# A change to a kernel

A Trainium2 kernel in raw Bass. Each change is traced through the code before it is run; then its result is given, and at the end why.

## The inputs

From the reference program:

~~~python
D_MODEL = 1024
BATCH = 1
SEQ = 128
DEPTH = 2
DEC_BATCH = 1
DEC_SEQ = 512
PAST_LEN = 128
GRID_W = 64
N_EVEN = (DEPTH + 1) // 2
N_ODD = DEPTH // 2
NORM_EPS = 1e-6
GDN_HEADS = 4
GDN_DK = 128
GDN_DV = 128
GDN_CONV_W = 5
GDN_CHUNK = 64
HY_CH = 512
HY_ORDER = 2
HY_CONV_W = 3
HY_EMB = 33
HY_BANDS = (HY_EMB - 1) // 2
HY_FILTER_HIDDEN = 64
HY_DECAY_TARGET = 1e-2
HY_SHORT_DECAY_PCT = 0.3
HY_LONG_DECAY_PCT = 1.5
GQA_HEADS = 4
GQA_KV_HEADS = 2
GQA_HEAD_DIM = 128
MLA_HEADS = 4
MLA_Q_RANK = 256
MLA_KV_RANK = 128
MLA_NOPE_DIM = 128
MLA_ROPE_DIM = 64
MLA_V_DIM = 128
ROPE_THETA = 10000.0
Q_BLOCK = 128
GDN_QK_W = GDN_HEADS * GDN_DK
GDN_W = GDN_HEADS * GDN_DV
EVEN_SPLITS = (GDN_QK_W, GDN_QK_W, GDN_W, 2 * GDN_HEADS, 2 * GDN_HEADS, GDN_W, HY_CH, HY_CH, HY_CH, HY_CH)
EVEN_IN = sum(EVEN_SPLITS)
EVEN_MIX = GDN_W + HY_CH
GQA_W = GQA_HEADS * GQA_HEAD_DIM
GQA_KV_W = GQA_KV_HEADS * GQA_HEAD_DIM
MLA_W = MLA_HEADS * MLA_V_DIM
ODD_IN = sum(ODD_SPLITS)
~~~

The reference program's inputs, by name, type and shape:

~~~text
x_prompt: float32 [1, 128, 1024]
x_sample: float32 [1, 512, 1024]
state_gdn_fwd: float32 [1, 1, 4, 128, 128]
state_gdn_bwd: float32 [1, 1, 4, 128, 128]
cache_gqa_k: float32 [1, 1, 128, 2, 128]
cache_gqa_v: float32 [1, 1, 128, 2, 128]
cache_mla_ckv: float32 [1, 1, 128, 128]
cache_mla_kpe: float32 [1, 1, 128, 64]
c: float32 [1, 1024]
c_ctx: float32 [1024]
mod_w: float32 [2, 1024, 3072]
mod_b: float32 [2, 3072]
pre_norm_g: float32 [2, 1024]
post_norm_g: float32 [2, 1024]
even_in_w: float32 [1, 1024, 4112]
gdn_conv_w: float32 [1, 5, 1536]
gdn_a_log: float32 [1, 2, 4]
gdn_dt_bias: float32 [1, 2, 4]
gdn_norm_g: float32 [1, 128]
hyena_conv_w: float32 [1, 3, 1536]
hyena_conv_b: float32 [1, 1536]
hyena_ffn_w1: float32 [1, 33, 64]
hyena_ffn_b1: float32 [1, 64]
hyena_ffn_w2: float32 [1, 64, 64]
hyena_ffn_b2: float32 [1, 64]
hyena_ffn_w3: float32 [1, 64, 2048]
hyena_sin_freq: float32 [1, 2, 64]
hyena_bias: float32 [1, 2, 512]
even_out_w: float32 [1, 1024, 1024]
odd_in_w: float32 [1, 1024, 2496]
gqa_q_norm_g: float32 [1, 128]
gqa_k_norm_g: float32 [1, 128]
mla_q_norm_g: float32 [1, 256]
mla_q_up: float32 [1, 256, 768]
mla_kv_norm_g: float32 [1, 128]
mla_kv_up: float32 [1, 128, 1024]
odd_out_w: float32 [1, 1024, 1024]
~~~

## The kernel

This version passes the check below. Parts that the changes do not touch are left out, as marked.

~~~python
import math
from contextlib import ExitStack
import numpy as np
import concourse.bass as bass
from concourse import mybir
F32 = mybir.dt.float32
I32 = mybir.dt.int32
ALU = mybir.AluOpType
ACT = mybir.ActivationFunctionType
AXX = mybir.AxisListType.X
P = 128
D = 1024
KD = D // P
LS, LP = 512, 128
NT = (LS + LP) // P
TS = LS // P
TP = TS
TOK = LS + LP
H = 4
# ... lines 20 to 25 left out
WC = 256
WSLOTS = 3
ZPAD = TOK + 8
CMW = TOK + 4
# ... lines 30 to 44 left out
def scan_steps():
    fills = [("scan0.a", 2), ("scan0.b", 4)]
    for i in range(1, NT):
        fills += [("scan%d.a" % i, 6), col(SCANNED[i]), row(SCANNED[i + 1]), ("scan%d.b" % i, 4 if i < NT - 1 else 2)]
    return fills
SEVEN = (1, 2, 3, 4)
SPEC_PAIRS = [("spec%d" % n, 2) for n in range(10)]
FILLS = [("film", 2), ("vectors", 2), ("film2", 2), row((0, 0)),
         ("filt0", 2 * NT), col((0, 0)), row((0, 1)), row((0, 2)), ("filt1", 2 * NT)] \
    + SPEC_PAIRS[0:2] + [col((0, 1)), col((0, 2)), row((0, 3))] + SPEC_PAIRS[2:3] + [col((0, 3)), row((0, 4))] \
    + SPEC_PAIRS[3:5] + [col((0, 4)), row((0, 5))] + SPEC_PAIRS[5:6] + [col((0, 5)), row((0, 6))] \
    + SPEC_PAIRS[6:8] + [col((0, 6)), row((0, 7))] + SPEC_PAIRS[8:9] + [col((0, 7))] + SPEC_PAIRS[9:10] \
    + [("hT0", 2 * NT)] + with_two("hv0", 0) + [("ab", 2)] + with_two("hv1", 2, 7) + [("tr_ab", 2)] + with_two("hx10", 4, 7) + [("tr_hv", NT)] \
    + [("hx11", 7), ("hx20", 7)] \
    + [("tr_hx", NT), ("fft0", 10), ("hx21", 3), ("hg0", 3), ("fft0_back", 5), ("fft1", 10), ("hg1", 3),
       ("in_q0", 3), ("fft1_back", 5), ("in_q1", 3), ("in_k0", 7), ("cumsum", 1), ("tr_q", NT), ("in_k1", 7), ("in_v0", 7), ("tr_k", NT),
         ("keys01", 4), ("in_v1", 3), ("in_z1", 3),
         ("keys2", 2), ("inv0", CHAINS[0]), ("inv0_0", 3 * CHAINS[0]), ("keys3", 2),
         ("inv0_1", 3 * CHAINS[0]), ("keys4", 2), ("inv0_2", 2 * CHAINS[0]), ("tr_v", NT), ("in_z0", 3),
         row(SCANNED[0]), ("inv1", CHAINS[1]), ("inv1_0", 3 * CHAINS[1]), ("inv1_1", 3 * CHAINS[1]), ("inv1_2", 2 * CHAINS[1]),
         col(SCANNED[0]), row(SCANNED[1])] + scan_steps() + [
         col(SCANNED[-1]), ("tr_o0", 1), ("out0.0", 4), ("tr_o", NT - 1), ("out0.1", 4), ("out0.2", 4), ("hT1.0", 2),
# ... lines 67 to 74 stand in the diff
         ("sample", 4), ("sample", 5), ("sample", 6), ("prompt", 4), ("sample", 7)]
FIRST_LATENT = 5
OUT_ORDER = [TP, 0, 1, 2, 3]
def fill_starts(fills):
    start, at = {}, 0
    for name, n in fills:
        start[name] = at
        at += n
    return start
def scan_fill(start, step, k):
    if k < 6:
        return start["scan%d.a" % step] + k - (4 if step == 0 else 0)
    return start["scan%d.b" % step] + k - (8 if step == NT - 1 else 6)
def unit_fills(start):
    at = start["att"]
    table = [{"s": start["score%d" % u]} if u < 2 else None for u in range(len(UNITS))]
    order = []
    for u in range(len(UNITS)):
        order += [("t", u)] + ([("s", u + 2)] if u + 2 < len(UNITS) else []) + [("p", u)]
    for kind, u in order:
        n = {"s": 5, "t": 5, "p": 1}[kind] if UNITS[u][0] == "sample" else 1
        table[u] = dict(table[u] or {}, **{kind: at})
# ... lines 97 to 99 left out
def inverse_fills(start):
    keys = {0: start["keys01"], 1: start["keys01"] + 2, 2: start["keys2"], 3: start["keys3"], 4: start["keys4"]}
# ... lines 102 to 105 left out
    return groups, keys
# ... lines 107 to 159 left out
def program(nc, a, out, consts):
    start = fill_starts(FILLS)
    ctx = ExitStack()
    with ctx:
# ... lines 164 to 168 left out
        gate_dram = [nc.dram_tensor(f"gate_rows{n}", (2, D), F32, kind="Internal").ap() for n in range(2)]
        decay_dram = nc.dram_tensor("decay_rows", (2 * DECAYS,), F32, kind="Internal").ap()
        ctx.enter_context(nc.allow_non_contiguous_dma("small parameter vectors"))
        hT = sb("hT", [P, KD, TOK])
        mix = sb("mix", [P, 8, TOK])
# ... lines 174 to 197 left out
        phase = sb("phase", [P, 28704])
        def view(at, *shape):
            n = int(np.prod(shape))
            v = phase[:, at:at + n]
            if len(shape) == 1:
                return v
            names = "abcd"[:len(shape)]
            return v.rearrange(f"p ({' '.join(names)}) -> p {' '.join(names)}",
                               **{k: s for k, s in zip(names, shape)})
        x = xreg[:, 0:NT * D].rearrange("p (t d) -> p t d", t=NT)
# ... lines 208 to 218 left out
        sqs = pflat[:, 0:D]
        sqs_l = [mflat[:, 0:D], sqs]
        window = mflat[:, 0:NT * 512].rearrange("p (t n) -> p t n", t=NT)
        w3 = mflat[:, 2560:2560 + 2048].rearrange("p (o s c) -> p o s c", o=2, s=2)
        pos_rows, skip_rows = view(18944, TOK), view(19584, 1024)
        rows = view(26120, 256)
        abw, ab_parts = view(26120, KD, 32), view(26640, TOK)
        film_w = view(26376, 264)
        h2, turns, turns_f = view(26640, TOK), view(27280, TOK), view(27920, TOK)
# ... lines 228 to 231 left out
        HALF = TOK // 2
# ... lines 233 to 242 left out
        qT, kT = view(7680, H, TOK), view(10240, H, TOK)
# ... lines 244 to 251 left out
        kd = view(27408, 2, 512)
        xs = xreg[:, :]
        hflat = hT[:, :, :].rearrange("p k n -> p (k n)")
        dec = [xs[:, n:n + 1024].rearrange("p (d n) -> p d n", d=2) for n in (0, 1024)]
        def two(ap):
            return ap.rearrange("p (d n) -> p d n", d=2)
        Tinv = [two(view(n, 1024)) for n in (0, 1024)] + [two(hflat[:, n:n + 1024]) for n in (0, 1024, 2048)]
        Xl = [two(mflat[:, n:n + 512]) for n in (0, 512)] + [two(hflat[:, n:n + 512]) for n in (3072, 3584, 4096)]
        wall = wring[:, :, :, :].rearrange("p s k c -> p (s k c)")
        LT = [two(wall[:, n:n + 1024]) for n in (0, 1024, 2048, 3072)] + [two(xs[:, 4128:5152])]
        TH = [H * len(g) for g in GROUPS]
        small = [view(5120, 960), pflat]
        decay_rows = view(27408, 2, P)
        near = [m[:, 0:BASE * n].rearrange("p (h c) -> p h c", h=n) for m, n in zip(small, TH)]
        base = [[m[:, at:at + BASE * n].rearrange("p (h c) -> p h c", h=n) for at in (192, 192 + BASE * n)]
                for m, n in zip(small, TH)]
        bases = [m[:, 192:192 + 2 * BASE * n].rearrange("p (h c) -> p h c", h=2 * n) for m, n in zip(small, TH)]
        part = [[m[:, at:at + BASE * n].rearrange("p (h c) -> p h c", h=n) for at in (576, 768)] for m, n in zip(small, TH)]
        strip = [m[:, 576:576 + 2 * BASE * n].rearrange("p (h c) -> p h c", h=n) for m, n in zip(small, TH)]
        def spread(n, e):
            v = xs[:, 2048 + 192 * e:2240 + 192 * e] if e < 10 else view(27408 + 192 * (e - 10), 192)
            return v[:, 0:BASE * TH[n]].rearrange("p (h c) -> p h c", h=TH[n])
        gm0 = [two(xs[:, n:n + 1024]) for n in (2048, 3072)]
        rr, vn, S, Sp = dec[0], dec[1], gm0[0], gm0[1]
        y_l = [view(7680, NT, D), view(0, NT, D)]
        gb_l = [view(12800, 2, D), view(17152, 2, D)]
        xn = view(23040, NT, D)
        ztm, v_all = view(0, NT, 5, WC), view(6400, NT + 1, WC)
        rope, g_rows = view(7936, TS, 384), view(9472, 3, P)
        q_up, kv_up = view(9856, 2, 768), view(11392, 1024)
        c_k, c_ckv, c_kpe = view(12416, 2 * P), view(12672, P), view(12800, 2 * ROPE)
        oq, ok = view(13056, H, TOK), view(15616, 2, TOK + P)
# ... lines 284 to 290 stand in the diff
        wsum_half = [[view(12928 + 2048 * s + 512 * n, 4, P) for n in range(4)] for s in range(2)]
        out_mixed = [view(19200 + 1024 * n, 4, 2 * P) for n in range(4)]
        out_wsum = [view(13056 + 1024 * n, 4, WC) for n in range(4)]
        out_raw = view(7936, TS, 2 * WC)
        first, second, third = [view(27136 + 512 * n, 512) for n in range(3)]
        prob = [view(0, H, 640), view(2560, H, 640)]
        probT = [view(7936, NT, 512), view(10496, NT, 512)]
        GE, BE, CS, EG, NEG, TOT, KDF, GL, T0, T1, T3 = range(11)
        bank_full = [sem(f"bank_full{b}") for b in range(BANKS)]
        bank_free = [sem(f"bank_free{b}") for b in range(BANKS)]
        w_landed = [sem(f"w_landed{s}") for s in range(WSLOTS + 3)]
        dve_step = sem("dve_step")
        act_step = sem("act_step")
        pool_step = sem("pool_step")
        rows_in = sem("rows_in")
        film_in = sem("film_in")
        film2_in = sem("film2_in")
        film_col = sem("film_col")
        ident_in = sem("ident_in")
        cond_in = sem("cond_in")
        window_in = sem("window_in")
        tap_in = sem("tap_in")
# ... lines 313 to 319 left out
        odd_in = sem("odd_in")
# ... lines 321 to 415 left out
        def bank(f):
            return ps[:, f % BANKS, :]
        def wait_full(eng, f):
            eng.wait_ge(bank_full[f % BANKS], f // BANKS + 1)
        def wait_free(eng, f):
            if f >= BANKS:
                eng.wait_ge(bank_free[f % BANKS], f // BANKS)
        def wait_drained(eng, f):
            eng.wait_ge(bank_free[f % BANKS], f // BANKS + 1)
        def full(f):
            return bank_full[f % BANKS]
        def free(f):
            return bank_free[f % BANKS]
# ... lines 429 to 447 left out
        def toks(t):
            return slice(t * P, t * P + P)
# ... lines 450 to 509 left out
        def _(sp):
# ... lines 511 to 557 left out
            for n, t in enumerate(OUT_ORDER):
                sp.wait_ge(x_ready, NT + n + 1)
                dst = out["y_sample"][0, toks(t), :] if t < TS else out["y_prompt"][0]
                sp.dma_start(dst, x[:, t, :]).then_inc(y_stored, 16)
            sp.wait_ge(y_stored, 16 * NT)
        @block.gpsimd
        def _(pool):
# ... lines 565 to 599 left out
            def inverse_roots(dst, src, n, ready):
                chained(nc.gpsimd.tensor_scalar(src, src, 1.0 / n, EPS, ALU.mult, ALU.add))
                nc.gpsimd.tensor_tensor(dst, src, eps[:, 2:3].broadcast_to([P, src.shape[1]]), ALU.pow)\
                    .then_inc(ready, 1)
            for t in range(NT):
                pool.wait_ge(sq_ready, t + 1)
                inverse_roots(stat[:, 1, t:t + 1], stat[:, 0, t:t + 1], D, rstd_ready)
# ... lines 607 to 647 left out
            pool.dma_start(gb_l[0], gate_dram[0].unsqueeze(0).broadcast_to([P, 2, D])).then_inc(gate_in[0], 16)
# ... lines 649 to 654 left out
            for n, t in enumerate(NORM_ORDER):
                pool.wait_ge(ysq_ready, n + 1)
                inverse_roots(yst[:, 1, t:t + 1], yst[:, 0, t:t + 1], D, yrstd_ready)
                pool.wait_ge(sq_ready, NT + n + 1)
                inverse_roots(stat[:, 1, t:t + 1], stat[:, 0, t:t + 1], D, rstd_ready)
            pool.wait_ge(x_ready, NT)
            pool.dma_start(v_all[:, NT, :], a["cache_gqa_v"][0, 0].rearrange("t h d -> t (h d)")).then_inc(odd_in, 16)
            pool.dma_start(rope, consts["k_rope"].rearrange("(t p) n -> p t n", p=P)).then_inc(odd_in, 16)
            for n, nm in enumerate(("gqa_q_norm_g", "gqa_k_norm_g", "mla_kv_norm_g")):
                pool.dma_start(g_rows[:, n, :], a[nm].broadcast_to([P, P])).then_inc(odd_in, 16)
            pool.dma_start(q_up, a["mla_q_up"][0].rearrange("(k p) n -> p k n", p=P)).then_inc(odd_in, 16)
            pool.dma_start(kv_up, a["mla_kv_up"][0]).then_inc(odd_in, 16)
            pool.dma_start(c_k, a["cache_gqa_k"][0, 0].rearrange("t h d -> t (h d)")).then_inc(odd_in, 16)
            pool.dma_start(c_ckv, a["cache_mla_ckv"][0, 0]).then_inc(odd_in, 16)
            pool.dma_start(c_kpe.rearrange("p (r c) -> p r c", r=2),
                           a["cache_mla_kpe"][0, 0].unsqueeze(1).broadcast_to([P, 2, ROPE])).then_inc(odd_in, 16)
            wait_full(pool, st_f[5][7])
            nc.gpsimd.memset(qpT, 0.0).then_inc(wide_zero, 1)
            pool.wait_ge(onorm_ready, NT)
            wait_drained(pool, in_f[5][NT - 1])
            pool.dma_start(out["new_gqa_k"][0, 0].rearrange("t h d -> t (h d)"), ztm[:, TP, 2, :]).then_inc(stored, 16)
            pool.dma_start(out["new_gqa_v"][0, 0].rearrange("t h d -> t (h d)"), v_all[:, TP, :]).then_inc(stored, 16)
            pool.dma_start(out["new_mla_ckv"][0, 0], ztm[:, TP, 4, 0:RKV]).then_inc(stored, 16)
            pool.dma_start(out["new_mla_kpe"][0, 0], ztm[:, TP, 4, RKV:RKV + ROPE]).then_inc(stored, 16)
            pool.wait_ge(stored, 96)
            pool.wait_ge(gate_out[1], 32)
            wait_full(pool, start["v_up"] + NT)
            pool.dma_start(gb_l[1], gate_dram[1].unsqueeze(0).broadcast_to([P, 2, D])).then_inc(gate_in[1], 16)
            wait_full(pool, units[FIRST_LATENT - 1]["s"])
            for f in st_f[OUT_PAIR][6:8]:
                wait_chunk(pool, chunk_of[f])
            B11, B12, B21, B22 = chunk_halves(OUT_PAIR)
            T1, T2, T3, T4 = out_wsum
            nc.gpsimd.tensor_tensor(T3, B22, B12, ALU.subtract).then_inc(out_wsum_ready, 1)
            nc.gpsimd.tensor_tensor(T1, B12, B11, ALU.subtract).then_inc(out_wsum_ready, 1)
            pool.wait_ge(out_wsum_ready, 2)
            nc.gpsimd.tensor_tensor(T2, B22, T1, ALU.subtract).then_inc(out_wsum_ready, 1)
            pool.wait_ge(out_wsum_ready, 3)
            nc.gpsimd.tensor_tensor(T4, B21, T2, ALU.subtract).then_inc(out_wsum_ready, 1)
            for n, t in enumerate(OUT_ORDER):
                pool.wait_ge(ysum_ready, n + 1)
                inverse_roots(yst[:, 1, t:t + 1], yst[:, 0, t:t + 1], D, yrstd_ready)
        @block.scalar
        def _(act):
            steps = [0]
            def chained(ins):
                steps[0] += 1
                ins.then_inc(act_step, 1)
                act.wait_ge(act_step, steps[0])
            def square_x(layer, t):
                n = NORM_ORDER.index(t) if layer == 1 else t
                if layer == 0:
# ... lines 707 to 717 left out
            act.dma_start(pos_rows[0:33, LS:TOK], consts["k_pos_p"]).then_inc(film_in, 16)
# ... lines 719 to 724 left out
            def take_film(layer):
                act.wait_ge(col_ready, layer + 1)
                for n, (c0, c1) in enumerate(((0, LS), (LS, TOK))):
# ... lines 728 to 737 left out
            def take_modulation_rows(which):
# ... lines 739 to 745 left out
                nc.scalar.activation(rows_at[which], bank(f)[:, 0:WC], ACT.Copy).then_inc(free(f), 1)
# ... lines 747 to 758 left out
            nc.scalar.activation(vec1[:, :], bank(f)[:, 0:99], ACT.Copy).then_inc(free(f), 1)
            wait_full(act, f + 1)
            nc.scalar.activation(vec2[:, :], bank(f + 1)[:, 0:108], ACT.Copy).then_inc(free(f + 1), 1)
# ... lines 762 to 769 left out
            def take_even(f, dst):
                wait_full(act, f)
                nc.scalar.activation(dst, bank(f), ACT.Copy).then_inc(free(f), 1)
            def scale_x(t):
                act.wait_ge(rstd_ready, t + 1)
                nc.scalar.activation(x[:, t, :], x[:, t, :], ACT.Copy, scale=stat[:, 1, t:t + 1])\
# ... lines 776 to 799 left out
            def modulate_x(layer, places):
                for n in places:
# ... lines 802 to 806 left out
                    for k in range(4):
                        c = 0 if t < TS else 1
                        ins = nc.scalar.activation(hT[:, k, toks(t)], bank(f)[:, k * P:k * P + P],
# ... lines 810 to 813 left out
            def take_gates(f, m0):
# ... lines 815 to 818 left out
                nc.scalar.activation(mix[:, m0:m0 + 2, LS:TOK],
                                     bank(f + 2)[:, 0:2 * P].rearrange("p (m n) -> p m n", m=2), ACT.Silu)\
                    .then_inc(free(f + 2), 1)
            def take_rows(f, n, pair=()):
# ... lines 823 to 828 left out
                for m in range(2):
                    wait_full(act, f + m)
                    nc.scalar.activation(pad[:, m, 2:2 + LS], bank(f + m), ACT.Copy).then_inc(free(f + m), 1)
                wait_full(act, f + 2)
                nc.scalar.activation(pad[:, :, LS + 6:LS + 6 + LP],
                                     bank(f + 2)[:, 0:2 * P].rearrange("p (m n) -> p m n", m=2), ACT.Copy)\
# ... lines 835 to 837 left out
            def take_turned(f0, dst):
                for t in range(NT):
                    wait_full(act, f0 + t)
                    nc.scalar.activation(dst[:, t, :], bank(f0 + t), ACT.Copy).then_inc(free(f0 + t), 1)
            def copy_even_first(f, temps, before):
# ... lines 843 to 845 left out
                nc.scalar.activation(temps[0], bank(f)[:, 0:HALF], ACT.Copy).then_inc(free(f), 1)
            for n in range(5):
# ... lines 848 to 853 left out
                if n == 0:
                    for g, at in enumerate((slice(0, LS), slice(LS, TOK))):
                        f = start["ab"] + g
                        wait_full(act, f)
                        nc.scalar.activation(ab_parts[:, at], bank(f)[:, 0:at.stop - at.start], ACT.Copy)\
# ... lines 859 to 861 left out
            for o in range(2):
                for n, dst in enumerate((YP[:, 0, :], Ydiff[:, 0, :], YQ[:, 0, :], Ydiff[:, 2, :])):
                    take_even(start[f"fft{o}"] + 2 * n, dst)
# ... lines 865 to 874 left out
            def silu_rows(dst, src, n):
                for m in range(4):
                    act.wait_ge(conv_ready, n + m + 1)
                    if dst is src:
                        nc.scalar.activation(dst[:, m, :], src[:, m, :], ACT.Silu).then_inc(cm_ready, 1)
                    else:
                        nc.scalar.activation(dst[:, m, 0:LS], src[:, m, 0:LS], ACT.Silu)
                        nc.scalar.activation(dst[:, m, LS:TOK], src[:, m, CMP:CMP + LP], ACT.Silu).then_inc(cm_ready, 1)
# ... lines 883 to 894 left out
            def square_turned(f0, sums, dst=None):
                for t in range(NT):
                    f = f0 + t
                    wait_full(act, f)
                    if dst is not None:
# ... lines 900 to 904 left out
                    if dst is not None:
                        ins.then_inc(ss_ready, 1)
                        ins = nc.scalar.activation(dst[:, t, :], bank(f), ACT.Copy)
# ... lines 908 to 947 left out
            for n, g in enumerate(inv_groups):
                chains, nch = g["chains"], len(g["chains"])
                for m, (t, d) in enumerate(chains):
                    f = g["T1"] + m
                    wait_full(act, f)
                    nc.scalar.activation(Tinv[t][:, d, :], bank(f), ACT.Copy).then_inc(free(f), 1)
# ... lines 954 to 958 left out
                for l in range(len(LEVELS) - 1):
                    for m, (t, d) in enumerate(chains):
                        f = g["levels"][l] + 2 * nch + m
                        wait_full(act, f)
                        nc.scalar.activation(Uinv[:, 2 * t + d, :], bank(f), ACT.Copy).then_inc(free(f), 1)
# ... lines 964 to 966 left out
                for m, (t, d) in enumerate(chains):
# ... lines 968 to 970 left out
                    nc.scalar.activation(halves(Uinv[rows_d, 2 * t + d, :], 64)[:, :, 0, 1 - d, :],
                                         bank(f)[rows_d, 0:256].rearrange("p (h c) -> p h c", h=H), ACT.Copy)\
                        .then_inc(free(f), 1)
                if n == 0:
                    for t in range(NT):
                        f = start["tr_v"] + t
                        wait_full(act, f)
                        for h in range(H):
                            ins = nc.scalar.activation(v_tm[:, t, h * P:h * P + P], bank(f)[:, h * P:h * P + P], ACT.Copy,
# ... lines 980 to 1003 left out
            def take_output(layer, j, t, f):
                y = y_l[layer]
                wait_full(act, f)
                nc.scalar.activation(y[:, t, WC * j:WC * j + WC], bank(f)[:, 0:WC], ACT.Copy).then_inc(free(f), 1)
# ... lines 1008 to 1026 left out
            def take_tm(j, n):
# ... lines 1028 to 1030 left out
                nc.scalar.activation(ztm[:, t, j - (j > 3), 0:w], bank(f)[:, 0:w], ACT.Copy).then_inc(free(f), 1)
            def copy_first(s):
# ... lines 1033 to 1036 left out
                nc.scalar.activation(first[:, 0:w], bank(f)[:, 0:w], ACT.Copy).then_inc(free(f), 1)
            def take_pair(s):
                f = st_f[s][4]
                wait_full(act, f)
                for n, j in enumerate(PAIRS[s]):
                    ins = nc.scalar.activation(token_rows(j)[:, TP, :], bank(f)[:, n * WC:n * WC + WC], ACT.Copy)
                ins.then_inc(free(f), 1)
            def take_gate_pair(s):
# ... lines 1045 to 1047 left out
                nc.scalar.activation(mix[:, m0:m0 + 2, LS:TOK],
# ... lines 1049 to 1081 left out
            take_pair(0)
            take_modulation_rows(LAST[2])
            for f in st_f[0][4:8]:
                wait_drained(act, f)
            for t in range(2):
                square_columns(t, range(6))
            copy_first(1)
            for t in range(2, NT):
                square_columns(t, range(6))
            inverse_norms([(0, 6, P)])
            take_pair(1)
            take_modulation_rows(LAST[3])
            for n in range(NT):
                take_tm(5, n)
            for f in st_f[1][4:8]:
                wait_drained(act, f)
            wait_drained(act, in_f[5][NT - 1])
            for t in range(NT):
                square_columns(t, (6, 7))
            inverse_norms([(6, 7, P), (7, 8, RQ)])
            for s in range(2, 6):
                copy_first(s)
# ... lines 1104 to 1109 stand in the diff
                    f += 1
                    wait_full(act, f)
                    nc.scalar.activation(ok[:, :, toks(t)], bank(f)[:, 0:2 * P].rearrange("p (h c) -> p h c", h=2),
                                         ACT.Copy)
                    for k in range(2):
                        ins = nc.scalar.activation(mqT[:, k, toks(t)], bank(f)[:, (2 + k) * P:(3 + k) * P], ACT.Copy,
                                                   scale=vec1[:, 97 + k:98 + k])
                    ins.then_inc(free(f), 1)
                    f += 1
                    wait_full(act, f)
                    nc.scalar.activation(ckvT[:, toks(t)], bank(f)[:, 0:P], ACT.Copy)
                    nc.scalar.activation(kpT[:, toks(t)], bank(f)[:, P:2 * P], ACT.Copy).then_inc(free(f), 1)
                else:
                    wait_full(act, f)
                    nc.scalar.activation(ok[:, :, toks(t)], bank(f)[:, 0:2 * P].rearrange("p (h c) -> p h c", h=2),
                                         ACT.Copy)
                    nc.scalar.activation(ckvT[:, toks(t)], bank(f)[:, 2 * P:3 * P], ACT.Copy)
                    nc.scalar.activation(kpT[:, toks(t)], bank(f)[:, 3 * P:4 * P], ACT.Copy)\
                        .then_inc(free(f), 1)
            def exponentials(u):
                kind, h = UNITS[u]
                scale = (P if h < 4 else P + ROPE) ** -0.5
                f = units[u]["s"]
                if u >= 2:
                    wait_full(act, units[u - 2]["t"] + (4 if UNITS[u - 2][0] == "sample" else 0))
                for g in range(4):
                    act.wait_ge(max_ready, 4 * u + g + 1)
                    keys = slice(LS, 640) if kind == "sample" else slice(0, P)
                    if kind == "sample":
                        nc.scalar.activation(prob[u % 2][:, g, 0:LS], bank(f + 1 + g), ACT.Exp, scale=scale,
                                             bias=nmax[:, u % 2, g:g + 1], accum_out=ssum[:, u % 2, 0, g:g + 1])\
                            .then_inc(free(f + 1 + g), 1)
                    ins = nc.scalar.activation(prob[u % 2][:, g, keys], bank(f)[:, g * P:g * P + P], ACT.Exp,
                                               scale=scale, bias=nmax[:, u % 2, g:g + 1],
                                               accum_out=ssum[:, u % 2, 1, g:g + 1])
                ins.then_inc(free(f), 1)
            for t in range(NT):
                f = start["q_pe"] + t
# ... lines 1148 to 1153 stand in the diff
                nc.scalar.activation(qnT[:, h, 0:LS], bank(f), ACT.Copy).then_inc(free(f), 1)
            f = start["q_nope"] + H
            wait_full(act, f)
# ... lines 1157 to 1171 stand in the diff
                wait_full(act, f)
                half = rope_rows(t)
                act.wait_ge(wide_zero, 1)
                nc.scalar.activation(qpT[half, :, toks(t)], bank(f)[half, :].rearrange("p (h c) -> p h c", h=H),
                                     ACT.Copy).then_inc(free(f), 1)
            def take_probT(u):
                kind, h = UNITS[u]
                for k in range(5 if kind == "sample" else 1):
                    f = units[u]["t"] + k
                    wait_full(act, f)
                    nc.scalar.activation(probT[u % 2][:, k, :], bank(f), ACT.Copy).then_inc(free(f), 1)
            for u in range(len(UNITS)):
                take_probT(u)
                if u + 2 < len(UNITS):
                    exponentials(u + 2)
            squares = [0]
            def square_part(y, t, j):
                if squares[0]:
                    act.wait_ge(ypart_ready, squares[0])
                nc.scalar.activation(sqs[:, 0:WC], y, ACT.Square, accum_out=stat[:, 0, 4 * t + j:4 * t + j + 1])\
                    .then_inc(ypart_ready, 1)
                squares[0] += 1
# ... lines 1194 to 1212 left out
        def _(pe):
            def mm(o, l, r, first=True, last=True):
                return nc.tensor.matmul(o, l, r, start=first, stop=last)
# ... lines 1216 to 1255 left out
            mm(bank(f + 1)[:, 0:LP], film_w[0:33, 0:128], pos_rows[0:33, LS:TOK]).then_inc(full(f + 1), 1)
# ... lines 1257 to 1271 left out
            mm(bank(f + 1)[:, 0:LP], film_w[0:64, 128:256], h2[0:64, LS:TOK]).then_inc(full(f + 1), 1)
# ... lines 1273 to 1277 left out
            for o in range(2):
                for t in range(NT):
                    for s in range(2):
                        f = start[f"filt{o}"] + 2 * t + s
                        wait_free(pe, f)
                        mm(bank(f), h2[:, toks(t)], w3[:, o, s, :]).then_inc(full(f), 1)
# ... lines 1284 to 1325 left out
            def project_cm(f, pair=()):
# ... lines 1327 to 1354 left out
                for m in range(2):
                    for k in range(KD):
                        ins = mm(bank(f + 2)[:, m * P:m * P + P], w[:, k, m * P:m * P + P], hT[:, k, LS:TOK],
# ... lines 1358 to 1397 left out
            def turn4(f, src):
                wait_free(pe, f)
                for h in range(H):
                    ins = nc.tensor.transpose(bank(f)[:, h * P:h * P + P], src(h), idn)
                ins.then_inc(full(f), 1)
# ... lines 1403 to 1405 left out
            def turn_hyena(n):
                pe.wait_ge(conv_ready, 4 * n + 4)
                for t in range(NT):
                    turn4(tr_hy[n] + t, lambda m: cm[:, n, m, parity_cols(t)])
            def gather_ab():
                pe.wait_ge(ab_in, 48)
                for n, at in enumerate((slice(0, LS), slice(LS, TOK))):
# ... lines 1413 to 1419 left out
            def turn_ab():
                for n, tiles in enumerate((range(TS), (TP,))):
# ... lines 1422 to 1424 left out
                    for t in tiles:
                        ins = nc.tensor.transpose(bank(f)[:, t % TS * P:t % TS * P + P], ab_parts[:, toks(t)], idn)
# ... lines 1427 to 1436 left out
            for o in range(2):
# ... lines 1438 to 1461 left out
                if o == 0:
                    for r in (0, 2, 1, 3):
                        pe.wait_ge(Ysum_ready, 1 + r % 2)
                        wait_free(pe, f)
                        for k, part in enumerate((Yc, Ys)):
                            ins = mm(bank(f), idft[:, k, toks(r)], part[r], k == 0, k == 1)
# ... lines 1468 to 1474 left out
                else:
                    pe.wait_ge(Ysum_ready, 4)
                    for m in range(4):
                        wait_free(pe, f)
                        for r in (0, 2, 1, 3):
                            for k, part in enumerate((Yc, Ys)):
                                ins = mm(bank(f)[:, r:LS:4], part[r][:, m * P:m * P + P], idft[:, k, toks(r)],
# ... lines 1482 to 1493 left out
            def key_products(t):
                for m, other in enumerate((kT, qT)):
                    f = key_f[t] + m
                    wait_free(pe, f)
                    for h in range(H):
                        ins = mm(bank(f)[:, h * P:h * P + P], kT[:, h, toks(t)], other[:, h, toks(t)])
                    ins.then_inc(full(f), 1)
            def turn_cm(f0, src, ready, places):
                pe.wait_ge(cm_ready, ready)
                for t in range(NT):
                    turn4(f0 + t, lambda m: src[:, m, places(t)])
# ... lines 1505 to 1516 left out
            turn_cm(start["tr_q"], qT, 4, toks)
            project_keys(1)
            project_keys(2)
            turn_cm(start["tr_k"], kT, 8, toks)
# ... lines 1521 to 1524 left out
            for g in inv_groups:
# ... lines 1526 to 1530 left out
                for n, (t, d) in enumerate(chains):
                    pe.wait_ge(U1_ready, 2 * t + d + 1)
                    turn4(g["T1"] + n, lambda h: Uinv[:, 2 * t + d, h * P:h * P + P])
                for l, b in enumerate(LEVELS):
# ... lines 1535 to 1587 left out
                    for n, (t, d) in enumerate(chains):
                        wait_drained(pe, fl + nch + n)
                        turn4(fl + 2 * nch + n, lambda h: Tinv[t][:, d, h * P:h * P + P])
# ... lines 1591 to 1599 left out
            for i, s in enumerate(SCAN):
# ... lines 1601 to 1603 left out
                for d in range(2 if i else 0):
# ... lines 1605 to 1609 left out
                    for h in range(H):
                        ins = mm(bank(fs[d])[:, h * P:h * P + P], kT[:, h, toks(tt[d])], St[:, d, h * P:h * P + P])
                    ins.then_inc(full(fs[d]), 1)
                for d in range(2 if i else 0):
                    wait_free(pe, fs[2 + d])
                    for h in range(H):
                        ins = mm(bank(fs[2 + d])[:, h * P:h * P + P], qT[:, h, toks(tt[d])],
# ... lines 1617 to 1646 left out
            def turn_heads(n):
                pe.wait_ge(on_ready, n + 1)
                t = NORM_ORDER[n]
                turn4(tr_o_f[n], lambda h: o_acc[:, t, h * P:h * P + P])
            pick_modulation(SCANNED[-1])
            turn_heads(0)
            def project_out(j, t, f):
# ... lines 1654 to 1656 left out
                for k in range(KD):
                    ins = mm(bank(f)[:, 0:WC], mix[:, k, toks(t)], wchunk(i)[:, k, :], k == 0, k == KD - 1)
                ins.then_inc(full(f), 1)
            def turn_xn(n):
                pe.wait_ge(xn_ready, NT + n + 1)
                t = NORM_ORDER[n]
                for g in range(2):
                    turn4(turned_f[1][2 * n + g], lambda k: xn[:, t, (4 * g + k) * P:(4 * g + k + 1) * P])
            def project_tm(j, n):
# ... lines 1666 to 1673 left out
                for k in range(KD):
                    ins = mm(bank(f)[:, 0:w], hT[:, k, toks(t)], wchunk(i)[:, k, 0:w], k == 0, k == KD - 1)
# ... lines 1676 to 1696 left out
            def seven_products(s):
# ... lines 1698 to 1716 left out
                if s in WIDE:
                    for n, f in enumerate((X2, Z2)):
                        w = wchunk(chunk_of[f])
                        for k in range(KD):
                            ins = mm(bank(R)[:, n * WC:n * WC + WC], tokens[:, k, LS:TOK], w[:, k, :], k == 0,
                                     k == KD - 1)
                else:
                    w = wchunk(chunk_of[Z2])
                    for m in range(2):
                        for k in range(KD):
                            ins = mm(bank(R)[:, m * P:m * P + P], w[:, k, m * P:m * P + P], hT[:, k, LS:TOK],
                                     k == 0, k == KD - 1)
                ins.then_inc(full(R), 1)
                half_product(s, V2, A22, T4)
                half_product(s, X2, A12, B21)
                half_product(s, Z2, S4, B22)
            for n in range(NT):
                if n == NT - 2:
                    turn_xn(NT - 1)
                project_tm(0, n)
            gather_modulation(LAST[0])
            gather_modulation(LAST[1])
            seven_products(0)
            turn_modulation(LAST[0])
            turn_modulation(LAST[1])
            gather_modulation(LAST[2])
            seven_products(1)
            turn_modulation(LAST[2])
            gather_modulation(LAST[3])
            for n in range(NT):
                project_tm(5, n)
# ... lines 1748 to 1753 stand in the diff
                    pe.wait_ge(onorm_ready, t + 1)
                    turn4(f, lambda h: ztm[:, t, h // 2, (h % 2) * P:(h % 2) * P + P])
                    turn4(f + 1, lambda h: ztm[:, t, 2 + h // 2, (h % 2) * P:(h % 2) * P + P])
                    wait_free(pe, f + 2)
                    nc.tensor.transpose(bank(f + 2)[:, 0:P], ztm[:, t, 4, 0:P], idn)
# ... lines 1759 to 1765 stand in the diff
                    nc.tensor.transpose(bank(f)[:, 2 * P:3 * P], c_ckv, idn)
                    nc.tensor.transpose(bank(f)[:, 3 * P:4 * P], c_kpe, idn).then_inc(full(f), 1)
            def scores(u):
                kind, h0 = UNITS[u]
                f = units[u]["s"]
                def rope_product(o, h, t, keys):
                    half = rope_rows(t)
                    return nc.tensor.matmul(o, qpT[half, h - 4, toks(t)], kpT[half, keys], start=False, stop=True,
                                            tile_position=(half.start, 0))
# ... lines 1775 to 1781 stand in the diff
                    for g in range(4):
                        ins = product(bank(f)[:, g * P:g * P + P], h0, g, toks(NT))
                    ins.then_inc(full(f), 1)
                    if h0 < 4:
                        for g in range(4):
                            wait_free(pe, f + 1 + g)
                            product(bank(f + 1 + g), h0, g, slice(0, LS)).then_inc(full(f + 1 + g), 1)
                    else:
# ... lines 1790 to 1796 stand in the diff
                    wait_free(pe, f)
# ... lines 1798 to 1805 stand in the diff
                wait_free(pe, f)
# ... lines 1807 to 1838 stand in the diff
                wait_free(pe, f)
                mm(bank(f), ckvT[:, toks(t)], kw[:, :, P:2 * P]).then_inc(full(f), 1)
            for t in range(NT):
                f = start["tr_qpe"] + t
                if t < TS:
                    pe.wait_ge(qpe_ready, t + 1)
                else:
                    wait_drained(pe, start["q_pe"] + t)
                wait_free(pe, f)
                for h in range(H):
                    if t % 2:
                        src = qflat[:, WC * t + (h - 1) * ROPE:WC * t + (h + 1) * ROPE]
                        ins = nc.tensor.transpose(bank(f)[:, h * P:h * P + P], src, idn)
                    else:
                        ins = nc.tensor.transpose(bank(f)[0:ROPE, h * P:h * P + P], qpe[:, t, h * ROPE:(h + 1) * ROPE],
                                                  idn)
                ins.then_inc(full(f), 1)
            def turn_probabilities(u):
                kind, h0 = UNITS[u]
                f = units[u]["t"]
                pe.wait_ge(prob_ready, 4 * u + 4)
                n = 5 if kind == "sample" else 1
                for k in range(n):
                    turn4(f + k, lambda g: prob[u % 2][:, g, k * P:k * P + P])
            def values(u):
                kind, h0 = UNITS[u]
# ... lines 1865 to 1870 left out
                if kind == "sample":
                    for k in range(5):
                        ins = mm(bank(f), vals(h0, k if k < TS else NT), probT[u % 2][:, k, :], k == 0, k == 4)
                else:
                    for g in range(4):
                        ins = mm(bank(f)[:, g * P:g * P + P], vals(h0 + g, TP), probT[u % 2][:, 0, g * P:g * P + P])
                ins.then_inc(full(f), 1)
            for u in range(len(UNITS)):
# ... lines 1879 to 1882 left out
                if u + 2 == FIRST_LATENT:
                    wait_drained(pe, start["tr_qpe"] + NT - 1)
                if u == FIRST_LATENT:
                    wait_drained(pe, start["v_up"] + NT)
# ... lines 1887 to 1898 left out
        def _(dve):
# ... lines 1900 to 1916 left out
            for layer in range(2):
# ... lines 1918 to 1922 left out
                pieces = [(start[("film", "film2")[layer]] + n, c0, c1) for n, (c0, c1) in enumerate(((0, LS), (LS, TOK)))]
# ... lines 1924 to 2014 left out
            for c0, c1 in ((0, 2), (LS + 2, LS + 6), (TOK + 6, ZPAD)):
                ins = nc.vector.memset(pad[:, :, c0:c1], 0.0)
            ins.then_inc(pad_zero, 1)
            def modulate_x(layer, places):
                for n in places:
# ... lines 2020 to 2022 left out
                    for k in range(4, KD):
                        c = 0 if t < TS else 1
                        ins = ts(hT[:, k, toks(t)], bank(f)[:, (k - 4) * P:(k - 4) * P + P],
# ... lines 2026 to 2029 left out
            def convolve(f, width, w0, b0, dst, m0, parts=(0, 1), steps=None):
# ... lines 2031 to 2035 left out
                for m in parts:
                    o = dst[:, m0 + m, :]
# ... lines 2038 to 2128 left out
            for o in range(2):
# ... lines 2130 to 2195 left out
                else:
# ... lines 2197 to 2206 left out
                    tt(mix[:, 4:8, LS:TOK], hy_x2[:, :, CMP:CMP + LP], mix[:, 4:8, LS:TOK], ALU.mult)\
# ... lines 2208 to 2434 left out
            def take_heads(n):
                f, t = tr_o_f[n], NORM_ORDER[n]
                wait_full(dve, f)
                mv = mix[:, 0:4, toks(t)]
# ... lines 2439 to 2449 left out
            def post_norm(layer, n, t):
                y = y_l[layer]
                dve.wait_ge(yrstd_ready, NT * layer + n + 1)
                chained(stt(y[:, t, :], y[:, t, :], yst[:, 1, t:t + 1], gb_l[layer][:, 0 if t < TS else 1, :],
# ... lines 2454 to 2503 left out
            def add_products(s, f, dst, other, more=True):
                wait_full(dve, f)
                ins = tt(dst, block_of(s, bank(f)), block_of(s, other), ALU.add)
# ... lines 2507 to 2576 left out
            dve.wait_ge(odd_in, 160)
# ... lines 2578 to 2605 left out
            for t in range(NT):
                f = start["tr_att"] + 3 * t
                wait_full(dve, f)
                nc.vector.tensor_copy(oq[:, :, toks(t)], heads(bank(f))).then_inc(free(f), 1)
            for t in range(TS):
                wait_drained(dve, start["q_pe"] + t)
                rotate(qpe[:, t, :], 4, ROPE, rope[:, t, 2 * P:2 * P + ROPE],
# ... lines 2613 to 2643 left out
            def gate_output(u):
# ... lines 2645 to 2649 left out
                else:
                    tt(mix[:, h:h + 4, LS:TOK], heads(bank(f)), mix[:, h:h + 4, LS:TOK], ALU.mult).then_inc(free(f), 1)
# ... lines 2652 to 2654 left out
            for t in range(NT + 1):
                f = start["v_up"] + t
# ... lines 2657 to 2670 left out
            def gate_plain(j):
                for n, t in enumerate(OUT_ORDER):
# ... lines 2673 to 2678 left out
                    tt(y[:, t, quarter], bank(f)[:, 0:WC], gb_l[1][:, 0 if t < TS else 1, quarter], ALU.mult)\
# ... lines 2680 to 2695 left out
            def gate_tiles(r):
                for t in (2 * r, 2 * r + 1):
                    tt(y[:, t, WC:3 * WC], out_raw[:, t, :], gb_l[1][:, 0, WC:3 * WC], ALU.mult).then_inc(gated_ready, 1)
# ... lines 2699 to 2704 left out
            tt(y[:, TP, WC:3 * WC], bank(R), gb_l[1][:, 1, WC:3 * WC], ALU.mult).then_inc(free(R), 1)
# ... lines 2706 to 2721 left out
_OUTS = [('y_prompt', (1, LP, D)), ('y_sample', (1, LS, D)), ('new_gdn_fwd', (1, 1, H, P, P)),
# ... lines 2723 to 2728 left out
    arrays, ins, outs, tables = {}, {}, {}, {}
# ... lines 2730 to 2732 left out
        ins[name] = nc.dram_tensor(f"in_{name}", v.shape, mybir.dt.from_np(v.dtype), kind="ExternalInput").ap()
# ... lines 2734 to 2741 left out
~~~

## The check

Each version is built for the chip and then run in the instruction-level simulator with its race detector on. The run must end, and the outputs must be finite and agree with the reference within bounds. A version can fail by a data race, a semaphore race, a deadlock, NaN or inf, wrong values, a read of memory that it has not written, or a refusal by the build. The simulator fills memory that was never written with NaN and refuses most reads of bytes that still belong to an earlier tile.

## Change 1, to the kernel above

~~~diff
--- before.py
+++ after.py
@@ -67,8 +67,8 @@
          ("out0.3", 4), ("hT1.1", 2), ("out0.4", 4), ("hT1.2", 2), ("hT1.3", 2), ("in_tm0", 3), ("hT1.4", 2),
          ("in_tm0.3", 2), row(LAST[0]), row(LAST[1]), ("st0", 8), col(LAST[0]), col(LAST[1]), row(LAST[2]),
          ("st1", 8), col(LAST[2]), row(LAST[3]), ("in_tm5", NT), col(LAST[3]),
-         ("st2", 8), ("st3", 8), ("st4", 8), ("st5", 8), ("tr_att", 3 * NT + 1),
-         ("q_pe", NT), ("q_nope", 5), ("score0", 5), ("k_nope", 6), ("score1", 5), ("v_up", NT + 1), ("tr_qpe", NT),
+         ("st2", 8), ("st3", 8), ("st4", 8), ("st5", 8), ("tr_w", 3), ("tr_att", 3 * NT + 1),
+         ("q_pe", NT), ("absorb", 2), ("q_nope", 5), ("score0", 5), ("score1", 5), ("v_up", NT + 1), ("tr_qpe", NT),
          ("att", 8 * 11 + 2 * 3 - 1 - 10),
          ("out1_0", 1), ("att_last", 1), ("out1", NT - 1), ("out_pair", 8), ("out1_3", NT)]
 UNITS = [("sample", 0), ("sample", 1), ("sample", 2), ("sample", 3), ("prompt", 0),
@@ -284,7 +284,8 @@
         mqT, ckvT = view(17152, 2, TOK), view(18432, TOK + P)
         qnT, qpT = view(19200, H, TOK), view(21760, H, TOK)
         qflat = view(24320, NT * WC)
-        qpe, knT = view(24320, NT, WC), view(25600, H, TOK + P)
+        qpe = view(24320, NT, WC)
+        qwT, kwT, qkw = view(25600, 2, H, P), view(26624, H, P), view(27136, 2, H, P)
         vm, kpT = hflat[:, 0:3072].rearrange("p (t n) -> p t n", t=NT + 1), hflat[:, 3072:3072 + TOK + P]
         mixed = [view(23040 + 1024 * n, 4, 2 * P) for n in range(4)]
         wsum = [view(12928 + 1024 * n, 4, WC) for n in range(4)]
@@ -1104,6 +1105,10 @@
                 take_gate_pair(s)
                 if s < 5:
                     take_gate_columns(s)
+            for n, dst in enumerate((qwT[:, 0, :, :], qwT[:, 1, :, :], kwT)):
+                f = start["tr_w"] + n
+                wait_full(act, f)
+                nc.scalar.activation(dst, bank(f).rearrange("p (h c) -> p h c", h=H), ACT.Copy).then_inc(free(f), 1)
             for t in range(NT + 1):
                 f = start["tr_att"] + 3 * t
                 if t < NT:
@@ -1148,6 +1153,10 @@
                 wait_full(act, f)
                 nc.scalar.activation(qpe[:, t, :], bank(f)[:, 0:WC], ACT.Copy).then_inc(free(f), 1)
             take_gate_columns(5)
+            for k in range(2):
+                f = start["absorb"] + k
+                wait_full(act, f)
+                nc.scalar.activation(qkw[:, k, :, :], bank(f).rearrange("p (h c) -> p h c", h=H), ACT.Copy).then_inc(free(f), 1)
             for h in range(H):
                 f = start["q_nope"] + h
                 wait_full(act, f)
@@ -1157,15 +1166,6 @@
             nc.scalar.activation(qnT[:, :, LS:TOK], bank(f).rearrange("p (h c) -> p h c", h=H), ACT.Copy)\
                 .then_inc(free(f), 1)
             exponentials(0)
-            for h in range(H):
-                f = start["k_nope"] + h
-                wait_full(act, f)
-                nc.scalar.activation(knT[:, h, 0:LS], bank(f), ACT.Copy).then_inc(free(f), 1)
-            for g in range(2):
-                f = start["k_nope"] + H + g
-                wait_full(act, f)
-                nc.scalar.activation(knT[:, 2 * g:2 * g + 2, LS:TOK + P],
-                                     bank(f).rearrange("p (h c) -> p h c", h=2), ACT.Copy).then_inc(free(f), 1)
             exponentials(1)
             for t in range(NT):
                 f = start["tr_qpe"] + t
@@ -1748,6 +1748,11 @@
             turn_modulation(LAST[3])
             for s in range(2, 6):
                 seven_products(s)
+            qw = q_up.rearrange("p k (h c) -> p k h c", h=H)
+            kw = kv_up.rearrange("p (h c) -> p h c", h=H)
+            pe.wait_ge(odd_in, 160)
+            for n, weights in enumerate((qw[:, 0, :, :], qw[:, 1, :, :], kw)):
+                turn4(start["tr_w"] + n, lambda h: weights[:, h, 0:P])
             for t in range(NT + 1):
                 f = start["tr_att"] + 3 * t
                 if t < NT:
@@ -1759,7 +1764,6 @@
                     nc.tensor.transpose(bank(f + 2)[:, P:2 * P], ztm[:, t, 4, P:2 * P], idn)\
                         .then_inc(full(f + 2), 1)
                 else:
-                    pe.wait_ge(odd_in, 160)
                     wait_free(pe, f)
                     for h in range(2):
                         nc.tensor.transpose(bank(f)[:, h * P:h * P + P], c_k[:, h * P:h * P + P], idn)
@@ -1775,7 +1779,7 @@
                 def product(o, h, t, keys):
                     if h < 4:
                         return mm(o, oq[:, h, toks(t)], ok[:, h // 2, keys])
-                    mm(o, qnT[:, h - 4, toks(t)], knT[:, h - 4, keys], True, False)
+                    mm(o, qnT[:, h - 4, toks(t)], ckvT[:, keys], True, False)
                     return mm(o, qpT[:, h - 4, toks(t)], kpT[:, keys], False, True)
                 if kind == "sample":
                     wait_free(pe, f)
@@ -1790,7 +1794,7 @@
                         for pair in ((0, 1), (2, 3)):
                             for g in pair:
                                 wait_free(pe, f + 1 + g)
-                                mm(bank(f + 1 + g), qnT[:, h0 - 4, toks(g)], knT[:, h0 - 4, 0:LS], True, False)
+                                mm(bank(f + 1 + g), qnT[:, h0 - 4, toks(g)], ckvT[:, 0:LS], True, False)
                             for g in pair:
                                 rope_product(bank(f + 1 + g), h0, g, slice(0, LS)).then_inc(full(f + 1 + g), 1)
                 else:
@@ -1798,8 +1802,6 @@
                     for g in range(4):
                         ins = product(bank(f)[:, g * P:g * P + P], h0 + g, TP, toks(TP))
                     ins.then_inc(full(f), 1)
-            qw = q_up.rearrange("p k (h c) -> p k h c", h=H)
-            kw = kv_up.rearrange("p (h c) -> p h c", h=H)
             for t in range(NT):
                 f = start["q_pe"] + t
                 wait_drained(pe, start["tr_att"] + 3 * t + 1)
@@ -1807,32 +1809,32 @@
                 for k in range(2):
                     ins = mm(bank(f)[:, 0:WC], mqT[:, k, toks(t)], qw[:, k, :, P:P + ROPE], k == 0, k == 1)
                 ins.then_inc(full(f), 1)
+            for n in range(3):
+                wait_drained(pe, start["tr_w"] + n)
+            for k in range(2):
+                f = start["absorb"] + k
+                wait_free(pe, f)
+                for h in range(H):
+                    ins = mm(bank(f)[:, h * P:h * P + P], qwT[:, k, h, :], kwT[:, h, :])
+                ins.then_inc(full(f), 1)
+            for k in range(2):
+                wait_drained(pe, start["absorb"] + k)
             for h in range(H):
                 f = start["q_nope"] + h
                 wait_free(pe, f)
                 for k in range(2):
-                    ins = mm(bank(f), qw[:, k, h, 0:P], mqT[:, k, 0:LS], k == 0, k == 1)
+                    ins = mm(bank(f), qkw[:, k, h, :], mqT[:, k, 0:LS], k == 0, k == 1)
                 ins.then_inc(full(f), 1)
             f = start["q_nope"] + H
             wait_free(pe, f)
             for h in range(H):
                 for k in range(2):
-                    ins = mm(bank(f)[:, h * P:h * P + P], qw[:, k, h, 0:P], mqT[:, k, LS:TOK], k == 0, k == 1)
+                    ins = mm(bank(f)[:, h * P:h * P + P], qkw[:, k, h, :], mqT[:, k, LS:TOK], k == 0, k == 1)
             ins.then_inc(full(f), 1)
             for t in range(NT):
                 wait_drained(pe, start["tr_att"] + 3 * t)
             wait_drained(pe, start["tr_att"] + 3 * NT)
             scores(0)
-            for h in range(H):
-                f = start["k_nope"] + h
-                wait_free(pe, f)
-                mm(bank(f), kw[:, h, 0:P], ckvT[:, 0:LS]).then_inc(full(f), 1)
-            for g in range(2):
-                f = start["k_nope"] + H + g
-                wait_free(pe, f)
-                for h in range(2):
-                    ins = mm(bank(f)[:, h * WC:h * WC + WC], kw[:, 2 * g + h, 0:P], ckvT[:, LS:TOK + P])
-                ins.then_inc(full(f), 1)
             scores(1)
             for t in range(NT + 1):
                 f = start["v_up"] + t
~~~

### Trace

1. The diff, hunk by hunk.
 - FILLS: adds `("tr_w", 3)` before `tr_att` and `("absorb", 2)` after `q_pe`; drops `("k_nope", 6)`. PSUM fill numbers shift from `tr_att` on.
 - Views: `knT` at 25600 goes; `qwT`, `kwT` and `qkw` come in `phase`.
 - Scalar: three copies of `tr_w` into `qwT`/`kwT`; two copies of `absorb` into `qkw`; the `k_nope` copies go.
 - Tensor: `qw`, `kw` and `odd_in` 160 move up; `tr_w` transposes; latent `product` reads `ckvT` in place of `knT` at two places; absorb matmuls; `q_nope` uses `qkw`; `k_nope` matmuls go.

2. Fill bookkeeping. With W = `start["tr_w"]`, `tr_att` = W+3 with 3*5+1 = 16 fills, `q_pe` = W+19..W+23, `absorb` = W+24, W+25, `q_nope` = W+26..W+30, `score0` = W+31. Tensor issue order: `tr_w`, `tr_att`, `q_pe`, absorb, `q_nope`, `scores(0)`, `scores(1)`, `v_up`. This agrees with the table. The scalar drains in the same order: `tr_w`, `tr_att`, `q_pe`, `take_gate_columns(5)`, absorb, `q_nope`. No printed line names `start["k_nope"]` any more. The fills match.

3. Could the earlier `pe.wait_ge(odd_in, 160)` hang? The pool issues v_all, rope, three g_rows, q_up, kv_up, c_k, c_ckv and c_kpe: ten DMAs, 16 each, 160. They follow `pool.wait_ge(x_ready, NT)` and need none of the new fills. The threshold is reached, and `q_up`/`kv_up` have landed before the transposes read them.

4. Algebra and shapes. `qw[:, k, h, 0:P]` is [128 ranks, 128 nope]; its transpose `qwT[:, k, h, :]` is [nope, rank]. `kwT[:, h, :]` is [nope, latent]. `mm(bank, qwT, kwT)` gives lhsT.T @ rhs = [rank, latent], summed over nope. `mm(bank(f), qkw, mqT)` gives [latent, tokens], accumulated over k = 0, 1. The product with `ckvT[:, keys]` contracts over latent, which equals the former q·(kw^T ckv). A bank holds 4*128 = 512 fp32, so each fill fits. The operands are SBUF inputs with PSUM outputs, evacuated by the scalar engine: legal. The RoPE term is unchanged. Values agree, provided `ckvT` still holds the latents.

5. New buffers. `qwT` is 25600..26624, `kwT` 26624..27136, `qkw` 27136..28160, inside 28704. `mixed` spans 23040..27136 and `first`/`second` span 27136..28160, so there is overlap with the `st` stage. Can the scalar write `qwT` while a product of step 5 still reads `mixed`? The copy waits on `tr_w` full, and those transposes follow `seven_products(5)` on the tensor queue, where the Trainium skill's TensorE page says matmuls complete in program order. The tensor reads are finished.

6. Can the vector engine still be reading `first` or `second` when `qkw` is written? `q_pe`+4 = W+23 waits for the bank of W+15 = `tr_att`+12, which the vector engine frees by `tensor_copy(oq[:, :, toks(t)], ...)` at t = 4. That copy stands after the `add_products` work on the vector queue, which the skill gives as strict FIFO. Absorb follows on the tensor queue, and the scalar waits on absorb full. That chain covers the overwrite.

7. Reads of the new buffers. `wait_drained(pe, start["tr_w"] + n)` for n = 0..2 precedes absorb; `wait_drained(pe, start["absorb"] + k)` for both k precedes `q_nope`. `mqT` is covered by the existing `tr_att + 3*t + 1` waits in the `q_pe` loop. Each has a writer and a wait.

8. The moved read: `ckvT` in the latent scores. Its bytes are `view(18432, TOK + P)` = 18432..19200. Does anything else use them later? `gb_l = [view(12800, 2, D), view(17152, 2, D)]`, so `gb_l[1]` covers 17152..17152+2048 = 19200. All 768 words of `ckvT` lie under it, as do the 1280 of `mqT` (17152..18432).

9. Who writes `gb_l[1]`, and when? The pool does `wait_full(pool, start["v_up"] + NT)`, then `pool.dma_start(gb_l[1], gate_dram[1]...).then_inc(gate_in[1], 16)`. Before the change `v_up` and `k_nope` were the last readers of `ckvT`, both issued by the end of `v_up`, so that wait closed the reuse. `knT` at 25600..28672 lay outside `gb_l[1]`, so later latent scores were safe.

10. When do the latent scores run now? `FIRST_LATENT = 5`. Tensor order is `scores(0)`, `scores(1)`, `v_up`, `tr_qpe`, then the unit loop. At u = 3 the loop meets `if u + 2 == FIRST_LATENT: wait_drained(pe, start["tr_qpe"] + NT - 1)`, and score table entry u + 2 = 5 follows it. For that unit `product(bank(f)..., h0, g, toks(NT))` reads `ckvT[:, 640:768]`, and the pair loop reads `ckvT[:, 0:LS]`. All latent units, up to the last `("sample", 7)`, stand after `v_up` + NT is full, the event that releases the DMA.

11. Is there an order that saves the read? The pool's next wait, `wait_full(pool, units[FIRST_LATENT - 1]["s"])`, stands after the DMA and concerns unit 4. `wait_full(v_up + NT)` looks backwards only, `gate_out[1]` counts the store of the gate rows, and no printed tensor line waits on `gate_in[1]`. Such a wait would only make the read see gates anyway. So nothing places the DMA write after the reads, and by the printed lines nothing places the reads after the write. The DMA runs on its own queues, and only a wait of the pool before its issue or, in this kernel, its completion semaphore would order it against these reads.

12. Consequence. If the DMA lands first, the latent scores multiply `qnT` by rows of gate values: finite but wrong. If it lands late, the access is still unordered. The reads follow the release by at least `tr_qpe` and several attention units, so corruption is probable, yet the race detector meets the write and read of 18432..19200 as an unordered pair on any schedule.

13. Remaining places. `probT` over `q_up`/`kv_up` comes after `v_up`, and the moved transposes only read those earlier. `out_mixed` (19200..23296) and `qnT` keep their former relation. `ok` and `oq` are unchanged.

14. Weighing. The algebra, fills and new buffers close. The extended lifetime of `ckvT` under `gb_l[1]` does not: the pool's release is still tied to the former last reader. The forecast is a data race between the gate DMA's write and the latent score matmuls' reads, with wrong values the second possibility if an unseen wait ordered the pair the wrong way.

Verdict before the run: it fails with a data race (chance of passing: 4 in 100).

### Result

The version failed with a data race.

~~~text
RaceCondition: Single-core race (core 0)
READ(phase) without proper synchronization with prior op WRITE(phase) that updates gate_in1 to 16, but this READ only waited on gate_in1 >= 0. The prior op is SDMA packets on SWDGE queue 0 (qPoolDynamic) engines 0,1,2,3,4,5,6,7,8,9,10,11,12,13,14,15 (#34 on engine 0).
Prior Instruction I-398 :  PL DMACopy wait:S[bank_full3]>=66 out=[dt.float32@phase_set+17152:[[28704, 128], [1, 2048]]] in=[dt.float32@gate_rows1_set:[[0, 128], [1, 2048]]] queue=qPoolDynamic mode=Copy oob_is_err=True cce_op=AluOpType.bypass single_packet=False ant_dge_precooked=False  update:S[gate_in1]+=16
Current Instruction I-5253 :  PE Matmult wait:S[bank_free3]>=70 out=[dt.float32@ps_set+1536:[[4096, 128], [1, 128]]] in=[dt.float32@phase_set+19072:[[28704, 128], [1, 128]], dt.float32@phase_set+19200:[[28704, 128], [1, 128]]] start_tensor_calc=True stop_tensor_calc=False tile_size=(128, 128) tile_position=(0, 0) 
~~~

## Trying a fix

Steps 8 to 11 found it. I-398 is the `gb_l[1]` DMA, 2048 words from 17152, released by `bank_full3>=66`. I-5253 reads 128 words at 19072 = 18432 + 640, `ckvT[:, toks(NT)]`, against `qnT` at 19200. The release must follow the last latent scores, so the DMA moves; no space is needed.

~~~diff
--- before.py
+++ after.py
@@ -679,7 +679,4 @@
             pool.dma_start(out["new_mla_kpe"][0, 0], ztm[:, TP, 4, RKV:RKV + ROPE]).then_inc(stored, 16)
             pool.wait_ge(stored, 96)
-            pool.wait_ge(gate_out[1], 32)
-            wait_full(pool, start["v_up"] + NT)
-            pool.dma_start(gb_l[1], gate_dram[1].unsqueeze(0).broadcast_to([P, 2, D])).then_inc(gate_in[1], 16)
             wait_full(pool, units[FIRST_LATENT - 1]["s"])
             for f in st_f[OUT_PAIR][6:8]:
@@ -693,4 +690,7 @@
             pool.wait_ge(out_wsum_ready, 3)
             nc.gpsimd.tensor_tensor(T4, B21, T2, ALU.subtract).then_inc(out_wsum_ready, 1)
+            pool.wait_ge(gate_out[1], 32)
+            wait_full(pool, units[len(UNITS) - 1]["s"] + 4)
+            pool.dma_start(gb_l[1], gate_dram[1].unsqueeze(0).broadcast_to([P, 2, D])).then_inc(gate_in[1], 16)
             for n, t in enumerate(OUT_ORDER):
                 pool.wait_ge(ysum_ready, n + 1)
~~~

The last unit is `("sample", 7)`; its fifth score fill is the last tensor instruction to read `ckvT`, and matmuls finish in order, so its full count covers every earlier read. The `out_wsum` work keeps its place and its own wait. The new risk is a left-out wait on `gate_in[1]` that stands before those scores, which would deadlock; the gates are likely wanted only from `out1_0` on. A second race hidden by the first remains possible. Chance of passing: 85 in 100.

The patched version passed the check.

The run confirms that the moved DMA races with no read and leaves no deadlock, so the forecast's guess about left-out waits on `gate_in[1]` did no harm here; the patched version was not run on a chip. The try was loose in calling the fifth score fill the last tensor instruction to read `ckvT`: the last such read is the matmul of that fill for g = 3, and the `rope_product` after it, which reads `kpT`, raises the full count, so the wait still covers the read. The patch cures the fault and keeps the whole change. It gives up the overlap of the gate load with the attention units up to the last scores, and puts the load behind the `out_wsum` work too.

## Why change 1 failed

In the passing kernel the wait on `start["v_up"] + NT` sufficed: `k_nope` and `v_up` were the last readers of `ckvT`, and the later scores read `knT` (25600..28672), outside the gate rows.

The deciding rule, that engines synchronize only through semaphores, comes from the Trainium skill's architecture page. A result on a chip could be wrong too: gate rows landing before the later scores make them multiply queries by gates.

The trace in hindsight. Steps 8 to 11 decided it. Steps 3 and 6 rested partly on left-out lines: those that raise `x_ready` and part of the vector engine's order of work. The patched version keeps the algebra, fills and new buffers, so the simulator pass settles those doubts for the check. Step 12's wrong values were not run.

To carry over. When a change makes later instructions read a buffer, as here in place of a copy made from it, look for any other view over the same bytes and check that its writer's release wait still follows the new last reader.
